# A change to a kernel

A Trainium2 kernel in raw Bass. Each change is traced through the code before it is run; then its result is given, and at the end why.

## The inputs

From the reference program:

~~~python
D_MODEL = 1024
BATCH = 1
SEQ = 512
DEPTH = 2
HEAD_DIM = 64
N_MEM = 256
MEM_HEADS = 4
MEM_WIDTH = MEM_HEADS * HEAD_DIM
RWKV_HEADS = 12
RWKV_WIDTH = RWKV_HEADS * HEAD_DIM
DECAY_LORA = 64
AAA_LORA = 64
GATE_LORA = 128
SHIFT_WIDTH = 3 * RWKV_WIDTH + DECAY_LORA + AAA_LORA + GATE_LORA
A_IN_WIDTH = SHIFT_WIDTH + MEM_WIDTH
A_OUT_WIDTH = RWKV_WIDTH + MEM_WIDTH
DIL_GROUPS = ((128, 1), (512, 4), (2048, 16))
DIL_HEADS_PER_GROUP = 4
DIL_HEADS = DIL_HEADS_PER_GROUP * len(DIL_GROUPS)
DIL_WIDTH = DIL_HEADS * HEAD_DIM
DIL_BLOCK = 128
B_IN_WIDTH = DIL_WIDTH + MEM_WIDTH
B_OUT_WIDTH = DIL_HEADS_PER_GROUP * HEAD_DIM + MEM_WIDTH
D_FF = 2816
CONV_WIDTH = 3
ROPE_THETA = 10000.0
RMS_EPS = 1e-6
LNX_EPS = 64e-5
NEG_INF = -1e30
N_A = DEPTH // 2
N_B = DEPTH - N_A
kernel_name = "yoco_rwkv7_dilated_memory_convffn"
~~~

The reference program's inputs, by name, type and shape:

~~~text
x: float32 [1, 512, 1024]
mem: float32 [1, 256, 1024]
attn_norm: float32 [2, 1024]
a_w_in: float32 [1, 1024, 2816]
a_mu: float32 [1, 2560]
a_w0: float32 [1, 768]
a_w2: float32 [1, 64, 768]
a_a0: float32 [1, 768]
a_a2: float32 [1, 64, 768]
a_g2: float32 [1, 128, 768]
a_k_k: float32 [1, 768]
a_k_a: float32 [1, 768]
a_r_k: float32 [1, 12, 64]
a_lnx_w: float32 [1, 768]
a_lnx_b: float32 [1, 768]
a_w_out: float32 [1, 1024, 1024]
kv_norm: float32 [1024]
kv_w: float32 [1024, 1536]
kv_k_norm: float32 [64]
b_w_in: float32 [1, 1024, 1024]
b_q_norm: float32 [1, 64]
b_w_out: float32 [1, 512, 1024]
mem_norm: float32 [2, 1024]
mem_w_kv: float32 [2, 1024, 512]
mem_q_norm: float32 [2, 64]
mem_k_norm: float32 [2, 64]
ffn_norm: float32 [2, 1024]
ffn_w_up: float32 [2, 1024, 5632]
ffn_conv_w: float32 [2, 3, 5632]
ffn_conv_b: float32 [2, 5632]
ffn_w_down: float32 [2, 2816, 1024]
~~~

## The kernel

This version passes the check below. Parts that the changes do not touch are left out, as marked.

~~~python
from contextlib import ExitStack
import numpy as np
import concourse.bass as bass
from concourse import mybir
F32 = mybir.dt.float32
F32R = mybir.dt.float32r
ALU = mybir.AluOpType
ACT = mybir.ActivationFunctionType
AX = mybir.AxisListType
P = 128
HP = P // 2
T = 512
D = 1024
KD = D // P
HD = 64
NMEM = 256
MEMH = 4
PAIRS = 6
CHUNK = 64
NCH = T // CHUNK
CP = NCH // 2
PAD = CHUNK + 1
# ... lines 23 to 25 left out
RES = 4
SLOTS = 4
# ... lines 28 to 33 left out
NPAR = 10
MUK, MUR, MUV, PW0, PA0, KKP, KAP, RKP, LNW, LNB = range(NPAR)
N_QM0, N_LORA, N_OUTA, N_MLP0, N_QM1, N_Q, N_K, N_V, N_OUTB, N_MLP1, N_END = 0, 2, 4, 12, 72, 74, 80, 86, 92, 96, 156
# ... lines 37 to 43 left out
U_QM0, U_MK0, U_MK1, U_QM1, U_Q, U_K, U_END = 0, 2, 4, 6, 8, 14, 20
C_ID, C_ONE, C_BLK, C_ROT, C_TRI, C_ID64, C_SEL, C_LEV = 0, 128, 256, 384, 512, 640, 704, 708
C_RESET = C_LEV + (LEVELS + 1) * CHUNK
C_END = C_RESET + NCH * PAD
G_ATTN0, G_ATTN1, G_KV, G_FFN0, G_FFN1, G_MEM0, G_MEM1 = range(0, 56, 8)
G_KN, G_QN, G_MQ0, G_MQ1, G_MK0, G_MK1, MU_WA, MU_G = range(56, 64)
G_CONV = 64
G_PAIR = G_CONV + 2 * 2 * FT * 4
G_END = G_PAIR + PAIRS * NPAR
# ... lines 53 to 78 left out
def trunk(nc, xT, memT, consts, params, ropes, masks, w_small, w_mem, w_pairs, w_ring, outT):
    ctx = ExitStack()
    with ctx:
# ... lines 82 to 84 left out
        def sem(name):
            if name not in made:
                made[name] = ctx.enter_context(nc.semaphore(name))
            return made[name]
        y = sb("y", [P, KD, T])
        ring = sb("ring", [P, SLOTS, SLOTW])
        cst = sb("cst", [P, C_END])
        par = sb("par", [P, G_END])
        derived = sb("derived", [P, PAIRS * NPAR + 2])
        rstd = sb("rstd", [P, T])
        mem_k = sb("mem_k", [P, 2, 2, NMEM])
        mem_v = sb("mem_v", [P, 2, 2, MEMH * HD])
# ... lines 97 to 101 left out
        with ExitStack() as rwkv_layer:
            h_lo = tensor(rwkv_layer, "h_lo", [P, KD, T], F32R)
            h_hi = tensor(rwkv_layer, "h_hi", [P, KD, T], F32R)
            q_hi = tensor(rwkv_layer, "q_hi", [P, QSLOTS, QW], F32R)
            q_lo = tensor(rwkv_layer, "q_lo", [P, QSLOTS, QW], F32R)
            arena = tensor(rwkv_layer, "arena", [P, ARENA])
# ... lines 108 to 110 left out
        with ExitStack() as mlp_layer:
            in_hi = tensor(mlp_layer, "in_hi", [P, KD, T], F32R)
# ... lines 113 to 159 left out
        ones = cst[:, C_ONE:C_ONE + P]
        blk = cst[:, C_BLK:C_BLK + P]
        rot = cst[:, C_ROT:C_ROT + P]
        tri = cst[:, C_TRI:C_TRI + P]
# ... lines 164 to 169 left out
        def col(i):
            return par[:, i:i + 1]
# ... lines 172 to 175 left out
        at = [0]
        def part(*shape):
            n = int(np.prod(shape))
            a = arena[:, at[0]:at[0] + n]
            at[0] += n
            assert at[0] <= ARENA, at[0]
            if len(shape) == 2:
                a = a.rearrange("p (a b) -> p a b", b=shape[1])
            if len(shape) == 3:
                a = a.rearrange("p (a b c) -> p a b c", b=shape[1], c=shape[2])
            if len(shape) == 4:
                a = a.rearrange("p (a b c d) -> p a b c d", b=shape[1], c=shape[2], d=shape[3])
            return a
        lora, sig_g = part(T), part(T)
        ws, wg = part(P), part(P)
        kx, rx, vx, aa = part(T), part(T), part(T), part(T)
        lw, cc = part(NCH, PAD), part(NCH, PAD)
        e_pos, e_neg = part(NCH, PAD), part(NCH, PAD)
        rw_late = at[0]
# ... lines 195 to 202 left out
        tri_d = part(2, CP, 2, P)
        X, XT, Y1 = part(2, CP, CHUNK), part(2, CP, CHUNK), part(2, CP, CHUNK)
        CT = part(2 * LEVELS, CP, CHUNK)
        PQ = part(2, CP, 2, HD)
        MT, Rp, S = part(NCH, HD), part(NCH, CHUNK), part(NCH, HD)
# ... lines 208 to 217 left out
        assert rw_late + 7 * T == AT_AR
        at[0] = rw_late
        hn_a = (part(2, NMEM), part(2, NMEM), part(2, NMEM))
        memx = part(KD, NMEM)
# ... lines 222 to 228 stand in the diff
        at[0] = rw_late + 30 * T
        mem_first, mem_second = part(2, T), part(2, T)
        at[0] = rw_late + 35 * T
        mem_first_turned = part(2, T)
        psum = ctx.enter_context(nc.psum_tensor("bank", [P, 8, T], F32))
# ... lines 234 to 239 stand in the diff
        mem_turned = [a.rearrange("p t (h u) -> p t h u", u=P) for a in (mem_first_turned, y[:, 4:6, :])]
# ... lines 241 to 250 left out
        used = sem("ring_used")
        def flat(a):
            return a.rearrange("p a b -> p (a b)")
# ... lines 254 to 260 left out
        def flat2(a):
            return a.rearrange("p a b c -> p (a b c)")
# ... lines 263 to 270 left out
        def stats(k, p, b=None):
            at = 16 + 4 * k + 2 * p
# ... lines 273 to 298 left out
        block = ctx.enter_context(nc.Block())
# ... lines 300 to 306 stand in the diff
                sp.dma_start(ring[:, i, 0:w], w_ring[bass.ds(n, 1), :, 0:w].rearrange("a p w -> (a p) w"))\
                  .then_inc(landed[i], 16)
            ring_tile(0, 0)
# ... lines 310 to 315 stand in the diff
                sp.dma_start(wmem[l], w_mem[l]).then_inc(sem(f"wmem_in{l}"), 16)
            sp.dma_start(ws, w_small[0, :, 0:P]).then_inc(sem("ws_in"), 16)
            sp.dma_start(wg, w_small[0, :, P:2 * P]).then_inc(sem("wg_in"), 16)
            sp.wait_ge(used, N_OUTA)
            for i in range(3):
                sp.dma_start(ring[:, i, 0:TILEW], w_pairs[0, i]).then_inc(sem(f"wp_in{i}"), 16)
            with sp.Fori(1, PAIRS) as j:
                sp.wait_ge(sem("lora_mm"), 2 * j)
# ... lines 324 to 364 left out
            sp.dma_start(rope[:, :, :], ropes).then_inc(sem("tables_in"), 16)
# ... lines 366 to 379 left out
            sp.dma_start(mask[:, :, :], masks.rearrange("p (r t) -> p r t", t=6 * P)).then_inc(sem("tables_in"), 16)
# ... lines 381 to 389 left out
        def _(pe):
            def mm(out, lhsT, rhs, first=True, last=True):
                return nc.tensor.matmul(out, lhsT, rhs, start=first, stop=last, skip_group_check=True)
            def head_sum(u):
                _, sq, _, n = heads_of(u)
                pe.wait_ge(sem("hn_sqd"), u + 1)
                if u >= 2:
                    pe.wait_ge(sem("hn_sd"), u - 1)
                mm(bank[2 + u % 2][:, 0:n], blk, sq).then_inc(sem("hn_ss"), 1)
# ... lines 399 to 417 left out
                        pe.wait_ge(sem("h_ready"), k + 1)
# ... lines 419 to 422 left out
            def quartered_tile(out, n):
                for g in range(4 * n, 4 * n + 4):
                    quarter(out, None, g, g % 4 == 0, g % 4 == 3).then_inc(used if g % 4 == 3 else sem("q_used"), 1)
            pe.wait_ge(sem("tables_in"), 32)
# ... lines 427 to 435 left out
            for i in range(2):
                quartered_tile(bank[i][:, :], N_QM0 + i)
            for k in range(KD):
                pe.wait_ge(sem("msq"), k + 1)
                q = mm(bank[6][:, 0:NMEM], ones, memh[0][:, k, :], k == 0, k == KD - 1)
            q.then_inc(sem("mem_ss"), 1)
            pe.wait_ge(sem("x_acc"), KD - 1)
# ... lines 443 to 453 stand in the diff
                    pe.wait_ge(sem("hn_sqd"), u - 1)
                    for k in range(KD):
# ... lines 456 to 475 stand in the diff
                if c:
                    pe.wait_ge(sem("ma_exp"), 4 * g)
                elif l:
# ... lines 479 to 485 stand in the diff
                        q = mm(bank[b + hh][:, i * NMEM:(i + 1) * NMEM], mem_q[l][head(hh), i, c * P:(c + 1) * P], mem_k[head(hh), l, i, :])
                        if i:
                            q.then_inc(sem("ma_sc"), 1)
            def mem_turn(l, c):
                g = RES * l + c
                b = mem_banks[l][1]
                pe.wait_ge(sem("ma_pn"), g + 1)
                if c:
                    pe.wait_ge(sem("ma_pt"), 2 * g)
                elif l:
                    pe.wait_ge(sem("hn_e"), scale_count(U_END - 1))
                else:
                    pe.wait_ge(sem("x_sd"), 1)
                    pe.wait_ge(sem("mem_sd"), 1)
                for t in range(2):
                    for h in range(MEMH):
                        q = nc.tensor.transpose(bank[b + t][:, h * P:(h + 1) * P], mem_slots(l, c)[:, h, t * P:(t + 1) * P], ident)
                    q.then_inc(sem("ma_tr"), 1)
            def mem_outputs(l, c):
                g = RES * l + c
                b = mem_banks[l][2]
                pe.wait_ge(sem("ma_pt"), 2 * g + 2)
                if c:
                    pe.wait_ge(sem("ma_y"), g)
                elif l:
                    pe.wait_ge(sem("hn_done"), U_END)
                else:
                    pe.wait_ge(sem("w_sig"), 1)
                for i in range(2):
                    for t in range(2):
                        for hh in range(2):
                            h = 2 * i + hh
# ... lines 518 to 523 stand in the diff
                pe.wait_ge(sem("gr_ev"), 4 * j)
                pe.wait_ge(sem("tok_sb"), 3 * j - 1)
                for hh in range(2):
                    for c in range(CP):
                        for p in range(2):
                            at = (hh * CP + c) * CHUNK
                            q = mm(bank[7][head(p), at:at + CHUNK], Gm[head(p), hh, c, G_KA, :], Vtok[head(p), c, head(hh)])
                q.then_inc(sem("w1_mm"), 1)
            def inverse_y(j, v, post):
                pe.wait_ge(sem("ct"), LEVELS * j + (v + 1 - LEVELS))
                if v == 0:
                    pe.wait_ge(sem("x_one"), j)
# ... lines 536 to 539 left out
                for hh in range(2):
                    for c in range(CP):
                        for p in range(2):
                            at = (hh * CP + c) * CHUNK
                            q = mm(bank[4][head(p), at:at + CHUNK], CT[head(p), v * 2 + hh, c, :], X[head(p), hh, c, :])
                q.then_inc(sem("cx_mm"), 1)
            def inverse_d(j, v):
# ... lines 547 to 549 left out
                for hh in range(2):
                    for c in range(CP):
                        for p in range(2):
                            at = (hh * CP + c) * CHUNK // 2
# ... lines 554 to 569 left out
            def gram(j, half):
# ... lines 571 to 577 left out
                for c in range(2 * half, 2 * half + 2):
                    for i, f in enumerate((Kf, Bf)):
                        for p in range(2):
                            for hh in range(2):
                                at = (c % 2) * 2 * P + i * P
# ... lines 583 to 651 left out
            def step(j, front, back, post, fill):
# ... lines 653 to 665 left out
                for v in range(LEVELS):
# ... lines 667 to 669 left out
                    if v == 2 and front:
                        pe.wait_ge(sem("kk_sq"), j + 1)
                        pe.wait_ge(sem("a_sig"), j + 1)
                        for c in range(CP):
                            q = mm(bank[1][:, 2 * c:2 * c + 2], sc1[:, c * P:(c + 1) * P], head_sel)
                        q.then_inc(sem("kkss_mm"), 1)
# ... lines 676 to 682 stand in the diff
                        if post:
                            pe.wait_ge(sem("y_ln"), j - 1)
                        mm(bank[6][:, :], wg, sig_g).then_inc(sem("g_mm"), 1)
# ... lines 686 to 721 left out
            def quarters(j):
# ... lines 723 to 727 left out
                        .then_inc(sem("krv_mm" if g % 4 == 3 else "q_used"), 1)
# ... lines 729 to 744 stand in the diff
                step(j, True, True, True, quarters(j))
# ... lines 746 to 790 left out
                pe.wait_ge(sem("xsq"), KD * (q + 2))
# ... lines 792 to 827 left out
                pe.wait_ge(sem("xsq"), 3 * KD)
# ... lines 829 to 854 left out
                    pe.wait_ge(sem("ma_exp"), 4 * 2 * RES)
# ... lines 856 to 894 left out
            def weights(n):
# ... lines 896 to 902 left out
                for b, qs in ((0, range(0, 4)), (0, range(4, 6)), (1, range(4, 6)), (1, range(0, 4))):
                    for q in qs:
                        at = weight_block(b, q)
# ... lines 906 to 909 left out
            def outputs(n):
# ... lines 911 to 917 left out
                for q in range(6):
                    for b in range(2):
                        s = 2 * i + b + (4 * (q - 3) if q >= RES else 0)
                        at = weight_block(b, q)
# ... lines 922 to 932 left out
            for m in range(KD):
# ... lines 934 to 945 left out
                q.then_inc(used if b else sem("out_half"), 1)
            mlp(1, 5 * KD)
        @block.scalar
        def _(act):
            def root(out, in_, count, eps):
                return nc.scalar.activation(out, in_, ACT.Sqrt, bias=eps, scale=1.0 / count)
# ... lines 952 to 964 stand in the diff
            for i in range(2):
                act.wait_ge(used, N_QM0 + i + 1)
                nc.scalar.activation(qm_a[:, i, :], bank[i][:, :], ACT.Identity, scale=col(G_MQ0))
                nc.scalar.activation(qm_sq[:, i, :], bank[i][:, :], ACT.Square).then_inc(sem("hn_sqd"), 1)
            act.wait_ge(sem("derived"), 2)
            act.wait_ge(sem("mem_ss"), 1)
            root(mem_rs, bank[6][:, 0:NMEM], D, rms_eps).then_inc(sem("mem_sd"), 1)
# ... lines 972 to 978 left out
            def head_out(u):
                raw, sq, _, n = heads_of(u)
                act.wait_ge(sem("mk_mm"), u - 1)
                act.wait_ge(sem("hn_done"), u - 1)
                act.wait_ge(sem("hn_ss"), u - 1)
                copy(raw, bank[u % 2][:, 0:n])
                nc.scalar.activation(sq, bank[u % 2][:, 0:n], ACT.Square).then_inc(sem("hn_sqd"), 1)
            def head_root(u):
                _, _, rs, n = heads_of(u)
                act.wait_ge(sem("hn_ss"), u + 1)
                act.wait_ge(sem("hn_done"), u - 1)
                root(rs, bank[2 + u % 2][:, 0:n], HD, rms_eps).then_inc(sem("hn_sd"), 1)
            for u in range(2):
                token_root(u)
            act.wait_ge(sem("derived"), 4)
            for i, dst in enumerate((kx, rx)):
# ... lines 995 to 1020 stand in the diff
                for hh in range(2):
                    act.wait_ge(sem("ma_nb"), 2 * g + hh + 1)
                    if hh == 0 and c >= 2:
                        act.wait_ge(sem("ma_tr"), 2 * g - 2)
                    for i in range(2):
                        k = 2 * hh + i
                        nc.scalar.activation(mem_slots(l, c)[:, k, :], bank[b + hh][:, i * NMEM:(i + 1) * NMEM], ACT.Exp,
                                             bias=stat[:, 4 + k:5 + k], scale=mem_scale_at(l, i, c, hh),
                                             accum_out=stat[:, 8 + k:9 + k]).then_inc(sem("ma_exp"), 1)
            def mem_turned_out(l, c):
                g = RES * l + c
                b = mem_banks[l][1]
                if c:
                    act.wait_ge(sem("ma_o"), g)
                for t in range(2):
                    act.wait_ge(sem("ma_tr"), 2 * g + t + 1)
                    copy(mem_turned[l][:, t, :, :], bank[b + t][:, :].rearrange("p (h u) -> p h u", u=P)).then_inc(sem("ma_pt"), 1)
            def mem_output(l, c):
                g = RES * l + c
                act.wait_ge(sem("ma_o"), g + 1)
# ... lines 1041 to 1046 stand in the diff
                act.wait_ge(sem("cx_mm"), LEVELS * j + (v + 1 - LEVELS))
                copy(flat2(Y1), bank[4][:, :]).then_inc(sem("y1_sb"), 1)
            def state(j, c):
# ... lines 1050 to 1052 left out
                else:
                    act.wait_ge(sem("st_mm"), (NCH - 2) * j + (c + 1 - NCH))
                b = (c - 1) % 2
                nc.scalar.activation(S[:, c, :], bank[6 + b][:, (c - 1) // 2 * HD:((c - 1) // 2 + 1) * HD], ACT.Identity,
                                     scale=fS[:, c - 1:c]).then_inc(sem("s_up"), 1)
            def own_part(dst, b, j, k, sig):
                nc.scalar.activation(dst, bank[b][:, :], ACT.Identity, scale=dcol(j, k)).then_inc(sem(sig), 1)
            def step(j, front, back, post):
                if front:
# ... lines 1062 to 1064 left out
                    nc.scalar.activation(lw[:, :, 1:], bchunks(bank[0][:, :]), ACT.Sigmoid, bias=pcol(j, PW0))\
                        .then_inc(sem("w_sig"), 1)
                    act.wait_ge(sem("lora_mm"), 2 * j + 2)
                    if back:
# ... lines 1069 to 1075 stand in the diff
                if back:
                    act.wait_ge(sem("w1_mm"), j)
                    copy(WA[:, :, :, 0, :], bank[7][:, :].rearrange("p (h c d) -> p h c d", h=2, d=HD)).then_inc(sem("w1_sb"), 1)
                if front:
# ... lines 1080 to 1082 left out
                    nc.scalar.activation(fa, aa, ACT.Identity, scale=pcol(j, KAP), bias=dcol(j, KAP)).then_inc(sem("fa"), 1)
# ... lines 1084 to 1092 left out
                if post:
                    act.wait_ge(sem("y_sum"), 2 * j - 2)
                    root(ysd, ysd, HD, lnx_eps).then_inc(sem("y_sd"), 1)
                if front:
                    act.wait_ge(sem("krv_mm"), 3 * j + 1)
                    if back:
# ... lines 1099 to 1105 stand in the diff
                    act.wait_ge(sem("shifted"), 3 * j + 3)
                    nc.scalar.activation(kkr, kx, ACT.Identity, scale=pcol(j, KKP)).then_inc(sem("kkr"), 1)
                    act.wait_ge(sem("kkr"), j + 1)
                    if back:
# ... lines 1110 to 1118 stand in the diff
                    act.wait_ge(sem("yt_mm"), j - 1)
                    nc.scalar.activation(yln, bank[6][:, :], ACT.Identity, scale=pcol(j - 2, LNW), bias=pcol(j - 2, LNB))\
                        .then_inc(sem("y_ln"), 1)
                if back:
                    act.wait_ge(sem("g_mm"), j)
                    if post:
                        act.wait_ge(sem("y_out"), j - 1)
                    copy(gate, bank[6][:, :]).then_inc(sem("g_sb"), 1)
                if front:
# ... lines 1128 to 1136 stand in the diff
                if front:
                    act.wait_ge(sem("krv_mm"), 3 * j + 3)
                    if back:
# ... lines 1140 to 1148 stand in the diff
                        copy(flat2(PQ[:, hh, :, :, :]), bank[4 + hh][:, :]).then_inc(sem("pq_sb"), 1)
                    state(j, 1)
                    state(j, 2)
                if front:
                    act.wait_ge(sem("tok_mm"), 4 * j + 1)
                    copy(flat(Ktok), bank[0][:, :]).then_inc(sem("tok_sb"), 1)
                if back and not front:
# ... lines 1156 to 1185 left out
            act.wait_ge(sem("zeroed"), 1)
# ... lines 1187 to 1193 left out
                nc.scalar.activation(hi[:, k, :], x[:, k, :], ACT.Identity, scale=col(gain + k)).then_inc(sem("in_hi"), 1)
# ... lines 1195 to 1201 left out
                        nc.scalar.activation(residues(y[:, m, :]), by_residue(x[:, m, :]), ACT.Square).then_inc(sem("xsq"), 1)
# ... lines 1203 to 1207 left out
                        nc.scalar.activation(y[:, m, :], x[:, m, :], ACT.Square).then_inc(sem("xsq"), 1)
# ... lines 1209 to 1212 left out
            copy(out_high[PAIRS - 1], y[:, PAIRS - 1, :]).then_inc(sem("in_hi"), 1)
# ... lines 1214 to 1216 left out
            def mlp(l):
                for half in range(2):
                    up, down = mlp_tiles(l, half)
                    g0 = FT * l + HALF * half
                    def up_pair(p, q):
                        b = (g0 + q) % 2
                        for s in range(2):
# ... lines 1224 to 1230 left out
                            nc.scalar.activation(conv[:, 2 * b + s, :], up_raw[:, 2 * b + s, :], ACT.Identity,
                                                 scale=tap(l, tile, 2), bias=tap(l, tile, 3)).then_inc(sem("conv_own"), 1)
# ... lines 1233 to 1238 left out
            def split_at(p, n0, q):
# ... lines 1240 to 1243 left out
                turn = (n0 + 2 * q) // SLOTS
# ... lines 1245 to 1270 left out
                copy(out_b_operand(k)[0], y[:, k, :]).then_inc(sem("in_hi"), 1)
# ... lines 1272 to 1336 left out
        def _(dve):
            V = nc.vector
            V.memset(epsb[:, 0:1], RMS_EPS).then_inc(sem("derived"), 1)
            V.memset(epsb[:, 1:2], LNX_EPS).then_inc(sem("derived"), 1)
# ... lines 1341 to 1348 stand in the diff
            def stream_rstd(e):
                dve.wait_ge(sem("x_sd"), e + 1)
                V.reciprocal(rstd[:, :], rstd[:, :]).then_inc(sem("x_rc"), 1)
                dve.wait_ge(sem("x_rc"), e + 2)
            def lower(dst, src, high, sig):
                V.tensor_tensor(dst, src, high.bitcast(F32), ALU.subtract).then_inc(sem(sig), 1)
# ... lines 1355 to 1361 left out
            def head_norm(u, gain):
                raw, _, rs, n = heads_of(u)
                dve.wait_ge(sem("hn_sd"), u + 1)
                V.reciprocal(rs, rs).then_inc(sem("hn_rc"), 1)
                dve.wait_ge(sem("hn_rc"), u + 1)
                l, i = u // U_MK1, u % 2
                scaled(mem_k[:, l, i, :], raw, col(gain), rs, "hn_done")
            def gained_low(gain, k, at, hi=b_hi, lo=b_lo):
# ... lines 1370 to 1390 stand in the diff
                    .then_inc(sem("x_eps"), 1)
                dve.wait_ge(sem("x_eps"), n)
            def memory_query_scale(u):
                dve.wait_ge(sem("hn_ss"), u + 1)
                V.scalar_tensor_tensor(out=tok_stat(u), in0=bank[2 + u % 2][:, 0:8], scalar=1.0 / HD, in1=tok_eps,
                                       op0=ALU.mult, op1=ALU.add).then_inc(sem("hn_e"), 1)
                dve.wait_ge(sem("hn_sd"), u + 1)
# ... lines 1398 to 1413 stand in the diff
            for k in range(KD):
                scaled(memh[1][:, k, :], memx[:, k, :], col(G_MEM1 + k), mem_rs, "memh")
            for k in range(KD):
# ... lines 1417 to 1424 stand in the diff
                    dve.wait_ge(sem("hn_done"), (U_MK0, U_Q)[l])
                for hh in range(2):
                    dve.wait_ge(sem("ma_sc"), 2 * g + hh + 1)
                    V.tensor_reduce(stat[:, 2 * hh:2 * hh + 2], bank[mem_banks[l][0] + hh][:, :].rearrange("p (h t) -> p h t", t=NMEM),
                                    AX.X, ALU.max).then_inc(sem("ma_mx"), 1)
                    dve.wait_ge(sem("ma_mx"), 2 * g + hh + 1)
                    o = 32 + 16 * l + 2 * c + hh
                    V.scalar_tensor_tensor(out=stat[:, 4 + 2 * hh:6 + 2 * hh], in0=stat[:, 2 * hh:2 * hh + 2], scalar=-1.0,
                                           in1=tok[:, o:o + 9:8], op0=ALU.mult, op1=ALU.mult).then_inc(sem("ma_nb"), 1)
            def mem_normalised(l, c):
                g = RES * l + c
                dve.wait_ge(sem("ma_exp"), 4 * g + 4)
                V.reciprocal(stat[:, 12:16], stat[:, 8:12]).then_inc(sem("ma_rd"), 1)
# ... lines 1438 to 1443 stand in the diff
                dve.wait_ge(sem("dx_mm"), LEVELS * j + (v + 1 - LEVELS))
                last = v == LEVELS - 1
                xf = blocks(flat2(XT if last else X), v, int(last))
                V.tensor_tensor(xf, bank[5][:, 0:T // 2].rearrange("p (n b) -> p n b", b=2 << v), xf, ALU.add)\
# ... lines 1448 to 1453 left out
            def step(j, front, back, post):
                if post:
                    dve.wait_ge(sem("y_mm"), j - 1)
                    yp = psum[:, 4:6, 2 * P:4 * P].rearrange("p h (c d) -> p h c d", d=HD)
                    V.tensor_reduce(ysum, yp, AX.X, ALU.add).then_inc(sem("y_sum"), 1)
                    dve.wait_ge(sem("y_sum"), 2 * j - 3)
                    for hh in range(2):
# ... lines 1461 to 1466 stand in the diff
                    dve.wait_ge(sem("cum"), j + 1)
                    if back:
                        dve.wait_ge(sem("e_neg"), j)
# ... lines 1470 to 1479 stand in the diff
                if back:
                    inverse_add(j, 0)
                if post:
                    dve.wait_ge(sem("y_sd"), j - 1)
                    V.reciprocal(ysd, ysd).then_inc(sem("y_rc"), 1)
                    dve.wait_ge(sem("y_rc"), j - 1)
                    V.tensor_tensor(yc, yc, ysd.unsqueeze(3).to_broadcast([P, CP, 2, HD]), ALU.mult).then_inc(sem("yn"), 1)
# ... lines 1487 to 1496 stand in the diff
                    dve.wait_ge(sem("fa"), j + 1)
                    dve.wait_ge(sem("kkr"), j + 1)
                    dve.wait_ge(sem("shifted"), 3 * j + 3)
                    V.tensor_tensor(kx, kx, fa, ALU.mult).then_inc(sem("k2"), 1)
                if post:
                    dve.wait_ge(sem("y_ln"), j - 1)
                    V.tensor_tensor(yln, yln, bonus, ALU.add).then_inc(sem("y_b"), 1)
# ... lines 1504 to 1508 left out
                if front:
                    dve.wait_ge(sem("kkss_mm"), j + 1)
                    if back:
                        dve.wait_ge(sem("tri_d"), j)
                    V.tensor_scalar(d2.rearrange("p c h -> p (c h)"), bank[1][:, 0:2 * CP], 1e-24, None, ALU.max).then_inc(sem("d2"), 1)
# ... lines 1514 to 1521 stand in the diff
                if front:
# ... lines 1523 to 1527 left out
                    dve.wait_ge(sem("k2"), j + 1)
# ... lines 1529 to 1537 stand in the diff
                    dve.wait_ge(sem("shifted"), 3 * j + 4)
                    V.scalar_tensor_tensor(out=rrk, in0=rx, scalar=pcol(j, RKP), in1=kx, op0=ALU.mult, op1=ALU.mult)\
# ... lines 1540 to 1542 left out
                    V.tensor_tensor(AR[:, 1, :, :], tchunks(rx), e_pos[:, :, 1:], ALU.mult).then_inc(sem("ar"), 1)
# ... lines 1544 to 1546 left out
                    inverse_add(j, 4)
# ... lines 1548 to 1555 stand in the diff
                                    psum[:, 0:2, 0:CP * HD].rearrange("p w (c d) -> p w c d", d=HD),
                                    ident64.unsqueeze(1).unsqueeze(1).to_broadcast([P, 2, CP, HD]), ALU.add).then_inc(sem("mt_sb"), 1)
                    dve.wait_ge(sem("r_in"), j)
                    rp = Rp.rearrange("p (c w) t -> p w c t", w=2)
                    V.tensor_tensor(rp, psum[:, 0:2, 2 * P:4 * P].rearrange("p w (c t) -> p w c t", t=CHUNK), rp, ALU.add)\
                        .then_inc(sem("rp_sb"), 1)
                if front:
                    dve.wait_ge(sem("tri_d"), j + 1)
# ... lines 1564 to 1574 left out
            dve.wait_ge(sem("zeroed"), 1)
# ... lines 1576 to 1607 left out
            dve.wait_ge(sem("in_hi"), 2 * KD + 1)
# ... lines 1609 to 1644 left out
                V.reciprocal(tok_rstd, tok_rstd).then_inc(sem("x_rc"), 1)
# ... lines 1646 to 1653 left out
                dve.wait_ge(sem("tables_in"), 48)
# ... lines 1655 to 1680 left out
                    dve.wait_ge(sem("tables_in"), 64)
# ... lines 1682 to 1702 left out
                dve.wait_ge(sem("in_hi"), 5 * KD + 1 + i + 1)
# ... lines 1704 to 1748 left out
        def _(pool):
            G = nc.gpsimd
            def split_quarter(j, g):
# ... lines 1752 to 1775 left out
                G.tensor_tensor(q_hi[:, w, :], src, ones[:, 0:1].to_broadcast([P, QW]), ALU.mult)\
                    .then_inc(sem("q_high"), 1)
                pool.wait_ge(sem("q_high"), n + 1)
                G.tensor_tensor(q_lo[:, w, :], src, q_hi[:, w, :].bitcast(F32), ALU.subtract).then_inc(sem("q_split"), 1)
            for g in range(Q0):
                split_quarter(None, g)
# ... lines 1782 to 1792 stand in the diff
                if front:
                    for g in range(QSLOTS) if back else ():
                        split_quarter(j, g)
                if back:
                    pool.wait_ge(sem("e_neg"), j)
                    if post:
                        pool.wait_ge(sem("s_up"), (NCH - 1) * j - (NCH - 1))
# ... lines 1800 to 1804 left out
                    G.tensor_tensor(XT, Gm[:, :, :, G_BA, :], every(level(0)), ALU.mult).then_inc(sem("xt_in"), 1)
                    pool.wait_ge(sem("xt_in"), 2 * j - 1)
                    G.tensor_tensor(XT, XT, every(ident64), ALU.add).then_inc(sem("xt_in"), 1)
# ... lines 1808 to 1844 left out
                    q.then_inc(sem("tri_d"), 1)
# ... lines 1846 to 1860 left out
                    pool.wait_ge(sem("xsq"), KD * (q + 1) + m + 1)
# ... lines 1862 to 1883 left out
                    pool.wait_ge(sem("tables_in"), 48)
# ... lines 1885 to 1895 left out
def shape_constants():
    i = np.arange(P)
    cst = np.zeros((P, C_END), np.float32)
# ... lines 1899 to 1902 left out
    turn = np.zeros((P, P), np.float32)
# ... lines 1904 to 1943 left out
    cst, rope, masks = shape_constants()
# ... lines 1945 to 1975 left out
    par = np.zeros((P, G_END), f32)
# ... lines 1977 to 2006 left out
~~~

## The check

Each version is built for the chip and then run in the instruction-level simulator with its race detector on. The run must end, and the outputs must be finite and agree with the reference within bounds. A version can fail by a data race, a semaphore race, a deadlock, NaN or inf, wrong values, a read of memory that it has not written, or a refusal by the build. The simulator fills memory that was never written with NaN and refuses most reads of bytes that still belong to an earlier tile.

## Change 1, to the kernel above

~~~diff
--- before.py
+++ after.py
@@ -222,7 +222,7 @@
         memh = [part(KD, NMEM)]
         at[0] = rw_late + 12 * T
         qm_a, qm_sq, lora_raw = part(2, T), part(2, T), part(2, T)
-        x_sq = [lora_raw[:, 0, :], lora_raw[:, 1, :], qm_sq[:, 0, :], qm_sq[:, 1, :]]
+        x_sq = [lora, sig_g, kx, rx, vx, aa, lora_raw[:, 0, :], lora_raw[:, 1, :]]
         memh.append(part(KD, NMEM))
         wmem = [part(KD, 2 * MEMH * HD), part(KD, 2 * MEMH * HD)]
         acc, mem_rs = part(T), part(NMEM)
@@ -234,6 +234,7 @@
         bank = [psum[:, i, :] for i in range(8)]
         mem_q = qm_a, qm_b
         mem_banks = (4, 6, 0), (0, 2, 7)
+        mem_v_banks = (4, 5), (0, 1)
         def mem_slots(l, c):
             a = (mem_second if c % 2 else mem_first) if l == 0 else y[:, 0:2, :] if c % 2 else y[:, 6:8, :]
             return a.rearrange("p a (h t) -> p (a h) t", t=NMEM)
@@ -300,7 +301,7 @@
         @block.sync
         def _(sp):
             sp.dma_start(par[:, :], params).then_inc(sem("tables_in"), 16)
-            sp.dma_start(cst[:, :], consts).then_inc(sem("tables_in"), 16)
+            sp.dma_start(cst[:, 0:C_BLK], consts[:, 0:C_BLK]).then_inc(sem("tables_in"), 16)
             sp.dma_start(y[:, 0:4, :], xT[:, 0:4, :]).then_inc(sem("x_in"), 16)
             def ring_tile(n, i, wide=False):
                 w = SLOTW if wide else TILEW
@@ -310,6 +311,7 @@
             sp.dma_start(y[:, 4:8, :], xT[:, 4:8, :]).then_inc(sem("x_rest_in"), 16)
             ring_tile(1, 1)
             sp.dma_start(memx, memT).then_inc(sem("mem_in"), 16)
+            sp.dma_start(cst[:, C_BLK:], consts[:, C_BLK:]).then_inc(sem("mem_in"), 16)
             for n in range(2, SLOTS):
                 ring_tile(n, n)
             for l in range(2):
@@ -443,11 +445,11 @@
             for c in range(RES):
                 mm(bank[3][:, 2 * c:2 * c + 2], acc[:, c * P:(c + 1) * P], ones[:, 0:2])
             mm(bank[7][:, :], ones, acc).then_inc(sem("x_ss"), 1)
-            quartered_tile(bank[4][:, :], N_LORA)
+            for i in range(2):
+                quartered_tile(bank[4 + i][:, :], N_LORA + i)
             for i in range(2):
                 head_sums(U_QM0 + i)
-            quartered_tile(bank[5][:, :], N_LORA + 1)
-            def memory_keys_values(l):
+            def memory_keys(l):
                 pe.wait_ge(sem(f"wmem_in{l}"), 16)
                 for i in range(2):
                     u = (U_MK0, U_MK1)[l] + i
@@ -456,20 +458,14 @@
                         pe.wait_ge(sem("memh"), l * KD + k + 1)
                         q = mm(bank[u % 2][:, 0:NMEM], wmem[l][:, k, i * P:(i + 1) * P], memh[l][:, k, :], k == 0, k == KD - 1)
                     q.then_inc(sem("mk_mm"), 1)
-                if l:
-                    pe.wait_ge(sem("mv_out"), 2)
-                else:
-                    pe.wait_ge(sem("x_norm"), 2)
+            def memory_values(l, i):
+                for k in range(KD):
+                    q = mm(bank[mem_v_banks[l][i]][:, 0:NMEM], memh[l][:, k, i * P:(i + 1) * P],
+                           wmem[l][:, k, 2 * P:4 * P], k == 0, k == KD - 1)
+                q.then_inc(sem("mv_mm"), 1)
+            def memory_head_sums(l):
                 for i in range(2):
-                    for k in range(KD):
-                        q = mm(bank[4 + i][:, 0:NMEM], memh[l][:, k, i * P:(i + 1) * P],
-                               wmem[l][:, k, 2 * P:4 * P], k == 0, k == KD - 1)
-                    q.then_inc(sem("mv_mm"), 1)
-                    if i == 0:
-                        for u in range(2):
-                            head_sum((U_MK0, U_MK1)[l] + u)
-            for l in range(2):
-                memory_keys_values(l)
+                    head_sum((U_MK0, U_MK1)[l] + i)
             def mem_scores(l, c):
                 g = RES * l + c
                 b = mem_banks[l][0]
@@ -479,7 +475,7 @@
                     pe.wait_ge(sem("hn_sqd"), U_END)
                     pe.wait_ge(sem("hn_done"), U_Q)
                 else:
-                    pe.wait_ge(sem("mv_out"), 4)
+                    pe.wait_ge(sem("mv_out"), 2)
                     pe.wait_ge(sem("hn_done"), U_MK1)
                 for i in range(2):
                     for hh in range(2):
@@ -518,6 +514,17 @@
                             q = mm(bank[b][head(hh), i * P:(i + 1) * P], mem_v[:, l, t, h * HD:(h + 1) * HD],
                                    mem_turned[l][:, t, 2 * hh + i, :], i == 0 and t == 0, t == 1)
                 q.then_inc(sem("ma_o"), 1)
+            memory_keys(0)
+            pe.wait_ge(sem("x_norm"), 2)
+            memory_values(0, 0)
+            memory_head_sums(0)
+            memory_values(0, 1)
+            memory_keys(1)
+            mem_scores(0, 0)
+            memory_head_sums(1)
+            memory_values(1, 0)
+            mem_scores(0, 1)
+            memory_values(1, 1)
             def two(c):
                 return [(p, hh) for p in range(2) for hh in range(2)]
             def w1_product(j):
@@ -676,7 +683,7 @@
                     if back:
                         inverse_d(j, v)
                     fill(3 + 2 * v)
-                    if v == 0 and post:
+                    if v == int(front) and post:
                         y_to_features(j)
                     if v == 2 and back:
                         pe.wait_ge(sem("wg_in"), 16 * j)
@@ -729,16 +736,15 @@
                 return one
             def first_quarters(g):
                 quarters(0)(g)
-                for turn, act_of in ((0, mem_scores), (5, mem_turn), (7, mem_outputs)):
-                    if g >= turn and (g - turn) % 3 == 0:
-                        act_of(0, (g - turn) // 3)
-                if g == 11:
-                    mem_outputs(0, 2)
-                    mem_turn(0, 3)
-                    mem_outputs(0, 3)
+                if g in (0, 3):
+                    mem_scores(0, 2 + g // 3)
+                if g in (2, 5, 8, 10):
+                    mem_outputs(0, (g - 1) // 3)
+                if g in (0, 2, 5, 8):
+                    mem_turn(0, (g + 1) // 3)
             pe.wait_ge(sem("lora_in"), 3)
             pe.wait_ge(sem("h_ready"), 2 * KD)
-            pe.wait_ge(sem("zeroed"), 1)
+            pe.wait_ge(sem("mv_out"), 4)
             step(0, True, False, False, first_quarters)
             step(1, True, True, False, quarters(1))
             for j in range(2, PAIRS):
@@ -952,13 +958,15 @@
             def copy(out, in_):
                 return nc.scalar.activation(out, in_, ACT.Copy)
             act.wait_ge(sem("tables_in"), 32)
+            act.wait_ge(sem("derived"), 3)
+            nc.scalar.activation(derived[:, PAIRS * NPAR:PAIRS * NPAR + 2], par[:, MU_WA:MU_WA + 2], ACT.Identity,
+                                 scale=-1.0, bias=ones[:, 0:1]).then_inc(sem("derived"), 1)
             for k in range(KD):
                 act.wait_ge(sem("x_in" if k < 4 else "x_rest_in"), 16)
                 nc.scalar.activation(h_hi[:, k, :], y[:, k, :], ACT.Identity, scale=col(G_ATTN0 + k)).then_inc(sem("in_hi"), 1)
-                if k >= 4:
-                    act.wait_ge(sem("x_acc"), max(k - 4, 1))
-                nc.scalar.activation(x_sq[k % 4], y[:, k, :], ACT.Square).then_inc(sem("xsq"), 1)
-            act.wait_ge(sem("mem_in"), 16)
+            for k in range(KD):
+                nc.scalar.activation(x_sq[k], y[:, k, :], ACT.Square).then_inc(sem("xsq"), 1)
+            act.wait_ge(sem("mem_in"), 32)
             for k in range(KD):
                 nc.scalar.activation(memh[0][:, k, :], memx[:, k, :], ACT.Square).then_inc(sem("msq"), 1)
             act.wait_ge(sem("x_acc"), KD - 1)
@@ -995,26 +1003,26 @@
                 act.wait_ge(sem("x_norm"), i + 1)
                 nc.scalar.activation(dst, lora_raw[:, i, :], ACT.Identity,
                                      scale=derived[:, PAIRS * NPAR + i:PAIRS * NPAR + i + 1]).then_inc(sem("own"), 1)
-            def memory_keys_values(l):
-                for i in range(2):
-                    head_out((U_MK0, U_MK1)[l] + i)
-                if l == 0:
-                    act.wait_ge(used, N_LORA + 2)
-                    for k in range(KD):
-                        act.wait_ge(sem("x_norm"), k + 3)
-                        copy(h_hi[:, k, :], y[:, k, :]).then_inc(sem("in_hi"), 1)
-                for i in range(2):
-                    act.wait_ge(sem("mv_mm"), 2 * l + i + 1)
-                    copy(mem_v[:, l, i, :], bank[4 + i][:, 0:NMEM]).then_inc(sem("mv_out"), 1)
-                    if i == 0:
-                        for u in range(2):
-                            head_root((U_MK0, U_MK1)[l] + u)
-            for l in range(2):
-                memory_keys_values(l)
             act.wait_ge(sem("shifted"), 2)
             nc.scalar.activation(lora[0:HD], kx[0:HD], ACT.Tanh).then_inc(sem("lora_in"), 1)
             copy(lora[HD:P], kx[HD:P]).then_inc(sem("lora_in"), 1)
             nc.scalar.activation(sig_g, rx, ACT.Sigmoid).then_inc(sem("lora_in"), 1)
+            def memory_value(l, i):
+                act.wait_ge(sem("mv_mm"), 2 * l + i + 1)
+                copy(mem_v[:, l, i, :], bank[mem_v_banks[l][i]][:, 0:NMEM]).then_inc(sem("mv_out"), 1)
+            for i in range(2):
+                head_out(U_MK0 + i)
+            for k in range(KD):
+                act.wait_ge(sem("x_norm"), k + 3)
+                copy(h_hi[:, k, :], y[:, k, :]).then_inc(sem("in_hi"), 1)
+            memory_value(0, 0)
+            for i in range(2):
+                head_root(U_MK0 + i)
+            memory_value(0, 1)
+            for i in range(2):
+                head_out(U_MK1 + i)
+            for i in range(2):
+                head_root(U_MK1 + i)
             def mem_exps(l, c):
                 g = RES * l + c
                 b = mem_banks[l][0]
@@ -1041,6 +1049,9 @@
                 for i in range(2):
                     q = copy(mem_result(l, i, c), bank[mem_banks[l][2]][:, i * P:(i + 1) * P])
                 q.then_inc(sem("ma_y"), 1)
+            for i in range(2):
+                mem_exps(0, i)
+                memory_value(1, i)
             def bchunks(a):
                 return a.rearrange("p (c t) -> p c t", t=CHUNK)
             def inverse_y(j, v):
@@ -1069,7 +1080,8 @@
                         act.wait_ge(sem("bb"), j)
                     nc.scalar.activation(aa, bank[1][:, :], ACT.Sigmoid, bias=pcol(j, PA0)).then_inc(sem("a_sig"), 1)
                     if not back:
-                        mem_exps(0, 0)
+                        mem_turned_out(0, 0)
+                        mem_exps(0, 2)
                 if post:
                     act.wait_ge(sem("yc"), j - 1)
                     nc.scalar.activation(flat2(ysq), flat2(yc), ACT.Square).then_inc(sem("y_sq"), 1)
@@ -1099,7 +1111,9 @@
                         act.wait_ge(sem("rk"), j)
                     own_part(kx, KRV_BANKS[0], j, MUK, "own")
                     if not back:
-                        mem_exps(0, 1)
+                        mem_output(0, 0)
+                        mem_turned_out(0, 1)
+                        mem_exps(0, 3)
                 if back:
                     inverse_y(j, 1)
                 if front:
@@ -1110,9 +1124,8 @@
                         act.wait_ge(sem("kkss_mm"), j)
                     nc.scalar.activation(sc1, kkr, ACT.Square).then_inc(sem("kk_sq"), 1)
                     if not back:
-                        mem_turned_out(0, 0)
-                        mem_exps(0, 2)
-                        mem_output(0, 0)
+                        mem_output(0, 1)
+                        mem_turned_out(0, 2)
                 if back:
                     inverse_y(j, 2)
                 if post:
@@ -1128,9 +1141,8 @@
                     act.wait_ge(sem("krv_mm"), 3 * j + 2)
                     own_part(rx, KRV_BANKS[1], j, MUR, "own")
                     if not back:
-                        mem_turned_out(0, 1)
-                        mem_exps(0, 3)
-                        mem_output(0, 1)
+                        mem_output(0, 2)
+                        mem_turned_out(0, 3)
                 if back:
                     inverse_y(j, 3)
                     inverse_y(j, 4)
@@ -1140,9 +1152,7 @@
                         act.wait_ge(sem("bonus"), j)
                     own_part(vx, KRV_BANKS[2], j, MUV, "own")
                     if not back:
-                        for c in range(2, RES):
-                            mem_turned_out(0, c)
-                            mem_output(0, c)
+                        mem_output(0, 3)
                 if back:
                     for hh in range(2):
                         act.wait_ge(sem("pq_mm"), 2 * j + (hh - 1))
@@ -1341,8 +1351,6 @@
             dve.wait_ge(sem("tables_in"), 32)
             V.tensor_scalar(derived[:, 0:PAIRS * NPAR], par[:, G_PAIR:G_END], -1.0, 1.0, ALU.mult, ALU.add)\
                 .then_inc(sem("derived"), 1)
-            V.tensor_scalar(derived[:, PAIRS * NPAR:PAIRS * NPAR + 2], par[:, MU_WA:MU_WA + 2], -1.0, 1.0, ALU.mult, ALU.add)\
-                .then_inc(sem("derived"), 1)
             def scaled(dst, src, gain, by, sig):
                 return V.scalar_tensor_tensor(out=dst, in0=src, scalar=gain, in1=by, op0=ALU.mult, op1=ALU.mult)\
                     .then_inc(sem(sig), 1)
@@ -1370,21 +1378,15 @@
                 dve.wait_ge(sem("in_hi"), KD + at + k + 1)
                 V.scalar_tensor_tensor(out=lo[:, k, :], in0=x[:, k, :], scalar=col(gain + k), in1=hi[:, k, :].bitcast(F32),
                                        op0=ALU.mult, op1=ALU.subtract).then_inc(sem("h_ready"), 1)
-            for k in range(KD + 1):
-                if k < KD:
-                    dve.wait_ge(sem("in_hi"), k + 1)
-                    V.scalar_tensor_tensor(out=h_lo[:, k, :], in0=y[:, k, :], scalar=col(G_ATTN0 + k), in1=h_hi[:, k, :].bitcast(F32),
-                                           op0=ALU.mult, op1=ALU.subtract).then_inc(sem("h_ready"), 1)
-                if k >= 2:
-                    dve.wait_ge(sem("xsq"), k)
-                    if k > 2:
-                        dve.wait_ge(sem("x_acc"), k - 2)
-                    V.tensor_tensor(acc, x_sq[0] if k == 2 else acc, x_sq[(k - 1) % 4], ALU.add).then_inc(sem("x_acc"), 1)
-            dve.wait_ge(sem("mem_sd"), 1)
-            V.reciprocal(mem_rs, mem_rs).then_inc(sem("x_rc"), 1)
-            dve.wait_ge(sem("x_rc"), 1)
             for k in range(KD):
-                scaled(memh[0][:, k, :], memx[:, k, :], col(G_MEM0 + k), mem_rs, "memh")
+                dve.wait_ge(sem("in_hi"), k + 1)
+                V.scalar_tensor_tensor(out=h_lo[:, k, :], in0=y[:, k, :], scalar=col(G_ATTN0 + k), in1=h_hi[:, k, :].bitcast(F32),
+                                       op0=ALU.mult, op1=ALU.subtract).then_inc(sem("h_ready"), 1)
+            for k in range(1, KD):
+                dve.wait_ge(sem("xsq"), k + 1)
+                if k > 1:
+                    dve.wait_ge(sem("x_acc"), k - 1)
+                V.tensor_tensor(acc, x_sq[0] if k == 1 else acc, x_sq[k], ALU.add).then_inc(sem("x_acc"), 1)
             def token_eps(b, e, n):
                 dve.wait_ge(sem("x_ss"), e)
                 V.tensor_scalar(tok_eps, bank[b][:, 0:8], RMS_EPS / D, RMS_EPS * RMS_EPS, ALU.mult, ALU.add)\
@@ -1398,16 +1400,21 @@
                 V.reciprocal(tok_stat(u), tok_stat(u)).then_inc(sem("hn_rc"), 1)
                 dve.wait_ge(sem("hn_rc"), u + 1)
                 V.tensor_scalar(tok_stat(u), tok_stat(u), HD ** -0.5, None, ALU.mult).then_inc(sem("hn_done"), 1)
+            dve.wait_ge(sem("mem_sd"), 1)
+            V.reciprocal(mem_rs, mem_rs).then_inc(sem("x_rc"), 1)
+            dve.wait_ge(sem("x_rc"), 1)
             token_eps(3, 1, 1)
+            for k in range(KD):
+                scaled(memh[0][:, k, :], memx[:, k, :], col(G_MEM0 + k), mem_rs, "memh")
             stream_rstd(0)
             def shifted(dst, src, mu, sig):
                 V.scalar_tensor_tensor(out=dst[:, 1:T], in0=src[:, 0:T - 1], scalar=mu, in1=dst[:, 1:T],
                                        op0=ALU.mult, op1=ALU.add).then_inc(sem(sig), 1)
-            for u in range(2):
-                memory_query_scale(u)
             for i in range(2):
                 dve.wait_ge(used, N_LORA + i + 1)
                 V.tensor_tensor(lora_raw[:, i, :], bank[4 + i][:, :], rstd[:, :], ALU.mult).then_inc(sem("x_norm"), 1)
+            for u in range(2):
+                memory_query_scale(u)
             for i, dst in enumerate((kx, rx)):
                 dve.wait_ge(sem("own"), i + 1)
                 shifted(dst, lora_raw[:, i, :], col(MU_WA + i), "shifted")
@@ -1417,8 +1424,6 @@
                 scaled(y[:, k, :], y[:, k, :], col(G_ATTN0 + k), rstd[:, :], "x_norm")
             for i in range(2):
                 head_norm(U_MK0 + i, G_MK0)
-            for i in range(2):
-                head_norm(U_MK1 + i, G_MK1)
             def mem_bound(l, c):
                 g = RES * l + c
                 if c == 0:
@@ -1438,6 +1443,12 @@
                 dve.wait_ge(sem("ma_rd"), g + 1)
                 V.tensor_tensor(mem_slots(l, c), mem_slots(l, c), stat[:, 12:16].unsqueeze(2).to_broadcast([P, MEMH, NMEM]), ALU.mult)\
                     .then_inc(sem("ma_pn"), 1)
+            mem_bound(0, 0)
+            for i in range(2):
+                head_norm(U_MK1 + i, G_MK1)
+            mem_normalised(0, 0)
+            mem_bound(0, 1)
+            mem_normalised(0, 1)
             def tchunks(a):
                 return a.rearrange("p (c t) -> p c t", t=CHUNK)
             def inverse_add(j, v):
@@ -1461,6 +1472,9 @@
                         q = V.scalar_tensor_tensor(out=yc[:, :, hh, :], in0=ysum[:, hh, :].unsqueeze(2).to_broadcast([P, CP, HD]),
                                                    scalar=-1.0 / HD, in1=yp[:, hh, :, :], op0=ALU.mult, op1=ALU.add)
                     q.then_inc(sem("yc"), 1)
+                if back:
+                    dve.wait_ge(sem("xt_in"), 2 * j)
+                    V.transpose(flat2(X), flat2(XT)).then_inc(sem("x_one"), 1)
                 if front:
                     dve.wait_ge(sem("w_sig"), j + 1)
                     V.tensor_tensor_scan(flat(lw), reset, flat(lw), 0.0, ALU.mult, ALU.add).then_inc(sem("cum"), 1)
@@ -1470,10 +1484,7 @@
                     V.tensor_tensor(cc, lw, lw[:, :, CHUNK // 2:CHUNK // 2 + 1].to_broadcast([P, NCH, PAD]), ALU.subtract)\
                         .then_inc(sem("cc"), 1)
                     if not back:
-                        mem_bound(0, 0)
-                if back:
-                    dve.wait_ge(sem("xt_in"), 2 * j)
-                    V.transpose(flat2(X), flat2(XT)).then_inc(sem("x_one"), 1)
+                        mem_bound(0, 2)
                 if post:
                     dve.wait_ge(sem("y_sq"), j - 1)
                     V.tensor_reduce(ysd, ysq, AX.X, ALU.add).then_inc(sem("y_sum"), 1)
@@ -1487,10 +1498,10 @@
                 if front:
                     dve.wait_ge(sem("own"), 3 * j + 3)
                     if not back:
-                        mem_normalised(0, 0)
+                        mem_normalised(0, 2)
                     shifted(kx, bank[KRV_BANKS[0]], pcol(j, MUK), "shifted")
                     if not back:
-                        mem_bound(0, 1)
+                        mem_bound(0, 3)
                 if back:
                     inverse_add(j, 1)
                 if front:
@@ -1514,8 +1525,7 @@
                     dve.wait_ge(sem("d2"), 2 * j + 1)
                     V.reciprocal(d2, d2).then_inc(sem("d2"), 1)
                     if not back:
-                        mem_normalised(0, 1)
-                        mem_bound(0, 2)
+                        mem_normalised(0, 3)
                 if back:
                     dve.wait_ge(sem("bonus_mm"), j)
                     V.tensor_tensor(bonus, bank[7][:, :], vx, ALU.mult).then_inc(sem("bonus"), 1)
@@ -1529,9 +1539,6 @@
                     V.tensor_tensor(Kf, tchunks(kx), e_neg[:, :, 1:], ALU.mult).then_inc(sem("kf"), 1)
                     dve.wait_ge(sem("own"), 3 * j + 4)
                     shifted(rx, bank[KRV_BANKS[1]], pcol(j, MUR), "shifted")
-                    if not back:
-                        mem_normalised(0, 2)
-                        mem_bound(0, 3)
                 if back:
                     inverse_add(j, 3)
                 if front:
@@ -1548,8 +1555,6 @@
                 if front:
                     dve.wait_ge(sem("own"), 3 * j + 5)
                     shifted(vx, bank[KRV_BANKS[2]], pcol(j, MUV), "shifted")
-                    if not back:
-                        mem_normalised(0, 3)
                 if back:
                     dve.wait_ge(sem("rp_mm"), j)
                     V.tensor_tensor(MT.rearrange("p (c w) d -> p w c d", w=2),
@@ -1782,11 +1787,11 @@
             for k in range(KD):
                 pool.wait_ge(sem("in_hi"), KD + k + 1)
                 G.tensor_tensor(h_lo[:, k, :], y[:, k, :], h_hi[:, k, :].bitcast(F32), ALU.subtract).then_inc(sem("h_ready"), 1)
+            G.memset(flat(lw)[:, 0:NCH * PAD:PAD], 0.0).then_inc(sem("zeroed"), 1)
             for g in range(QSLOTS):
                 split_quarter(0, g)
             pool.wait_ge(sem("mv_mm"), 4)
-            G.memset(flat(lw)[:, 0:NCH * PAD:PAD], 0.0)
-            G.tensor_copy(tri_d[:, :, :, 0, :], tri.unsqueeze(1).unsqueeze(1).to_broadcast([P, 2, CP, P])).then_inc(sem("zeroed"), 1)
+            G.tensor_copy(tri_d[:, :, :, 0, :], tri.unsqueeze(1).unsqueeze(1).to_broadcast([P, 2, CP, P]))
             def every(a):
                 return a.unsqueeze(1).unsqueeze(1).to_broadcast([P, 2, CP, CHUNK])
             def step(j, front, back, post):
~~~

### Trace

1. Hunks, in order.
 - `x_sq` becomes eight buffers: `lora, sig_g, kx, rx, vx, aa` and the two `lora_raw` rows.
 - `mem_v_banks = (4, 5), (0, 1)` is new.
 - The `cst` DMA splits: columns below `C_BLK` raise `tables_in`, the rest raise `mem_in`.
 - PE: both `N_LORA` tiles precede the head sums. `memory_keys_values` splits into keys, values and head sums. `mem_scores(0, 0)` and `mem_scores(0, 1)` move ahead, among layer 1's keys and values, and `mem_scores` waits for `mv_out` 2 instead of 4.
 - PE: `y_to_features` slot, `first_quarters` schedule, `zeroed` wait replaced by `mv_out` 4.
 - ACT: two `derived` columns, squares in their own loop, `mem_in` 32, memory copies reordered, `mem_exps(0, 0)` and `(0, 1)` ahead of the steps.
 - DVE: the residual, sum, scale and norm order; `mem_bound`/`mem_normalised` for c = 0, 1 ahead of the steps; the `X` transpose earlier.
 - Pool: `lw` memset with `zeroed` first; the `tri_d` copy loses its increment.

2. `x_sq`. Six of the parts lie below `rw_late`, and `lora_raw` is distinct. ACT writes `x_sq[k]` once each; DVE waits `xsq` k+1 before adding, from k=1 (xsq 2) to k=7 (xsq 8). Who overwrites a square early? `kx` is next written by ACT after `x_norm` 1, which DVE issues after its adds; `own` and `lora_in` come later still. `lora_raw` is written by DVE after the `acc` chain was consumed by `x_ss`, through `token_eps`. It closes.

3. Constants. Does PE read `blk` before it lands? PE's `head_sums(U_QM0)` follows its matmul on `msq`, whose squares ACT issues after `mem_in` 32, both DMAs in full. PE waits `msq` 8 before those sums, so `blk` has arrived. `ones` and the identity lie below `C_BLK` = 256, covered by `tables_in` 32. The sum 32 is all of `mem_in`, so no partial count is used.

4. `derived`. DVE raises it for two `epsb` memsets and the wide `tensor_scalar`: 3. ACT waits 3, computes `-1*par + 1` with `bias=ones[:, 0:1]`, raising it to 4; ACT later waits 4 before the `own` reads. It is the same value as before, a legal per-partition bias.

5. PE banks in the new order. `memory_values(0, i)` uses 4 and 5. `x_norm` 2 means DVE has read both lora banks there. `mem_scores(0, 0)` writes 4 and 5 after `mv_out` 2, which ACT raises after copying both. `memory_values(1, 0)` uses bank 0, last read by `head_out(4)`; `memory_head_sums(1)` before it waits `hn_sqd` 5 and 6, raised after those reads of banks 0 and 1. The banks close.

6. Does the order deadlock? `memory_keys(1)` needs `memh` 16, which DVE issues ahead of `head_norm(U_MK0)`. `mem_scores(0, 0)` needs `hn_done` 4, given by `head_norm(2)` and `(3)`, which need `hn_sd` from head sums issued earlier. DVE's `mem_bound(0, 0)` needs `ma_sc`, then `head_norm(4)` needs `hn_sd` 5, from PE's `memory_head_sums(1)` after the scores. ACT's `head_out(4)` needs `mk_mm` 3, `hn_done` 3, `hn_ss` 3. No cycle appears.

7. The moved exponentials write memory; which bytes? `mem_slots(0, 0)` is `mem_first`, at `at[0] = rw_late + 30 * T`. What else lies there? From `rw_late + 12 * T`:
 - `qm_a, qm_sq, lora_raw`: 2T each, ending at 18T.
 - `memh[1]`: 8*256 = 2048 = 4T, ending at 22T.
 - each `wmem`: 8 * (2*4*64) = 4096 = 8T. So `wmem[0]` is 22T to 30T and `wmem[1]` is 30T to 38T.
 - `acc` starts at 38T.

 Thus `mem_first`, 30T to 32T, is exactly `wmem[1][:, 0:2, :]`. `mem_second`, 32T to 34T, is `wmem[1][:, 2:4, :]`.

8. Is `wmem[1]` finished with by then? PE's new tail reads
 `memory_keys(1)`, `mem_scores(0, 0)`, `memory_head_sums(1)`, `memory_values(1, 0)`, `mem_scores(0, 1)`, `memory_values(1, 1)`.
 The values read `wmem[l][:, k, 2 * P:4 * P]` for k = 0 to 7. ACT's loop is `mem_exps(0, i)` then `memory_value(1, i)`, so `mem_exps(0, 0)` comes before ACT's wait for `mv_mm` 3.

 The exponential for hh=0, i=0 waits only `ma_nb` 1. That comes from DVE's `mem_bound(0, 0)`, which waits `ma_sc` 1 from `mem_scores(0, 0)`. All of that precedes `memory_values(1, 0)` on PE. The second one, k=1, writes `mem_first` columns 256 to 511, which are `wmem[1][:, 0, 256:512]`: the right operand of the k=0 matmul in `memory_values(1, 0)`.

9. Does anything else order that pair? After the scores PE waits only inside `memory_head_sums(1)`: `hn_sqd` 5 and 6, `hn_sd` 3 and 4. ACT gives `hn_sqd` 6 before `mem_exps`, but a wait on it does not place PE's value reads before or after the exponentials. ACT's `head_root(4)` and `(5)` wait `hn_ss` up to 6, raised by head sums that precede the value matmuls. So ACT's chain ends at the head sums. DVE's `mem_normalised(0, 0)` rewrites the same bytes after `ma_exp` 4, also without `mv_mm`. The Trainium skill's overview states that the engines run independently and meet only through semaphores, so these accesses race.

10. The second value tile is worse. `mem_scores(0, 1)` waits `ma_exp` 4*1 = 4, meaning all four exponentials of chunk 0 are done. `memory_values(1, 1)` follows it on PE and reads `wmem[1]` rows k=0 and 1 already holding probabilities. Layer 1's second half of `mem_v` is therefore wrong on every schedule. Earlier, ACT reached `mem_exps(0, 0)` only after copying `mv_mm` 4, through its old `memory_keys_values(1)`; the diff removes that wait from in front of it. `mem_exps(0, 1)` into `mem_second` races similarly with `memory_values(1, 1)`: it needs `ma_sc` 3 only.

11. Remaining places. Pool's `lw` memset lies below `rw_late`, outside the late aliases. The `tri_d` copy still waits `mv_mm` 4; its increment is gone, but later Pool work raises `tri_d`. Each Q7 core takes its share in order and an instruction completes when all eight have finished, as the skill's GPSIMD page says, so a later completion of full span covers the copy. The masking lines are left out. PE's `mv_out` 4 protects banks 0 and 1 for step 0. The `X` transpose keeps its `xt_in` wait.

12. Weighing. The unordered pair in step 9 is met first and stands on every schedule: ACT's exponential writes and PE's `memory_values(1, 0)` reads of one arena region with no semaphore between. The wrong values of step 10 would also appear, but only at the comparison at the end. With the race detector on, the forecast is a data race over `wmem[1]` and `mem_first`.

Verdict before the run: it fails with a data race (chance of passing: 3 in 100).

### Result

The version failed with a data race.

~~~text
RaceCondition: Single-core race (core 0)
WRITE(arena) without proper synchronization with prior op READ(arena) which is PE instruction #174, but this WRITE is only synchronized with PE instructions through #173.
Prior Instruction I-947 :  PE Matmult out=[dt.float32@bank_set:[[4096, 128], [1, 256]]] in=[dt.float32@arena_set+21024:[[26320, 128], [1, 256]], dt.float32@arena_set+14624:[[26320, 128], [1, 128]]] start_tensor_calc=True stop_tensor_calc=False tile_size=(128, 128) tile_position=(0, 0) 
Current Instruction I-7551 : ACT Activation out=[dt.float32@arena_set+21024:[[26320, 128], [1, 256]], dt.float32@stat_set+9:[[32, 128], [1, 1]]] in=[dt.float32@bank_set+2304:[[4096, 128], [1, 256]], dt.float32@stat_set+5:[[32, 128], [1, 1]], dt.float32@tok_set+40:[[64, 128], [1, 1]], 0] func=ActivationFunctionType.Exp  update:S[ma_exp]++1
~~~

## Trying a fix

Steps 7 to 10 found this. The WRITE at arena 21024 is the `k == 1` exponential of `mem_exps(0, 0)`, and I-947, PE #174, is the first matmul of `memory_values(1, 0)`. A repair needs both value tiles done before that exponential: a `mv_mm` 4 wait and values ahead of `mem_scores(0, 1)`.

~~~diff
--- before.py
+++ after.py
@@ -524,6 +524,6 @@
             memory_head_sums(1)
             memory_values(1, 0)
+            memory_values(1, 1)
             mem_scores(0, 1)
-            memory_values(1, 1)
             def two(c):
                 return [(p, hh) for p in range(2) for hh in range(2)]
@@ -1050,4 +1050,5 @@
                     q = copy(mem_result(l, i, c), bank[mem_banks[l][2]][:, i * P:(i + 1) * P])
                 q.then_inc(sem("ma_y"), 1)
+            act.wait_ge(sem("mv_mm"), 4)
             for i in range(2):
                 mem_exps(0, i)
~~~

Every read of `wmem[1]` now precedes `mv_mm` 4, which ACT awaits before writing either slot; DVE follows through `ma_exp`. PE reaches that count needing only `head_out` and `head_root` results that ACT has already issued, so no cycle forms. `mem_scores(0, 1)` alone waits for the exponentials. Banks 0 and 1 are free for both values after `hn_sqd` 6. A second hidden fault, in the moved `X` transpose or the uncounted `tri_d` copy, is the remaining risk. Chance of passing: 85 in 100.

The patched version passed the check.

The run confirms that the pair is now ordered and that nothing hidden behind it trips the check; the patched version was not run on a chip. The patch cures the fault and gives up the overlap of chunk 0's exponentials with layer 1's values. "needing only `head_out` and `head_root` results" is false: `mem_scores(0, 0)` also waits for `mv_out` 2, and `memory_keys(1)` for `memh`. Moving both buffers off `wmem[1]` is another place to mend.

## Why change 1 failed

The deciding rule, that engines meet only through semaphores, comes from the Trainium skill's overview; the missing order is shown by the code and the message. Before the change, ACT's `memory_keys_values(1)` waited for `mv_mm` 4 ahead of every exponential. A chip would be harmed: `memory_values(1, 1)` comes after `ma_exp` 4 and reads overwritten weights.

The trace in hindsight. Steps 7 to 9 decided it. Step 10's "already holding probabilities" is false: PE has waited for `ma_exp` 4 only, not `ma_pn`, so exponentials are certain there, their normalisation is not. Its "it needs `ma_sc` 3 only" is also false: ACT first awaits `mv_mm` 3 in `memory_value(1, 0)`, though that count does not cover `memory_values(1, 1)`, so the race it names stands. Its overwrite stands by the code but was not run to a comparison. The patched version removes it, and the `mem_second` race with it, since every exponential now follows `mv_mm` 4. Step 11's `tri_d` point rests on left-out lines; the pass raises no simulator objection to it.

To carry over. When a change moves a write into a reused arena region ahead of a semaphore wait, compute the region's offsets against its earlier tenant and check that some wait still ahead of the write can pass only after that tenant's last read is done.
